# A change to a kernel

A Trainium2 kernel in raw Bass. Each change is traced through the code before it is run; then its result is given, and at the end why.

## The inputs

From the reference program:

~~~python
D_MODEL = 2048
BATCH = 1
SEQ = 256
DEPTH = 1
CHUNK = 64
HEAD_DIM = 64
A_Q_HEADS = D_MODEL // 2 // HEAD_DIM
A_KV_HEADS = A_Q_HEADS // 8
A_GROUP = A_Q_HEADS // A_KV_HEADS
A_WINDOW = 128
A_WINDOW_CHUNKS = A_WINDOW // CHUNK
B_HEADS = D_MODEL // 2 // HEAD_DIM
B_LEFT_CHUNKS = 8
B_REL_CLIP = 256
T5_BUCKETS = 32
T5_MAX_DIST = 128
D_FF = -(-8 * D_MODEL // (3 * 256)) * 256
A_QW = A_Q_HEADS * HEAD_DIM
A_KVW = A_KV_HEADS * HEAD_DIM
B_W = B_HEADS * HEAD_DIM
IN_COLS = A_QW + 2 * A_KVW + 3 * B_W + 2 * D_MODEL
EPS = 1e-6
NEG = -1e30
kernel_name = 'hybrid_swa_sink_chunk_relbias_block'
_drawn_inputs = setup_inputs
def setup_inputs(seed: int = 0) -> dict:
    key = jax.random.key(seed)
    ks = jax.random.split(key, 17)
    def nrm(k, shape, scale):
        return jax.random.normal(k, shape, jnp.float32) * scale
    return {
        'x': nrm(ks[0], (BATCH, SEQ, D_MODEL), 1.0),
        'norm_mix_g': 1.0 + nrm(ks[1], (DEPTH, D_MODEL), 0.02),
        'w_in': nrm(ks[2], (DEPTH, D_MODEL, IN_COLS), D_MODEL ** -0.5),
        'q_norm_a': 1.0 + nrm(ks[3], (DEPTH, HEAD_DIM), 0.02),
        'k_norm_a': 1.0 + nrm(ks[4], (DEPTH, HEAD_DIM), 0.02),
        'sink_a': nrm(ks[5], (DEPTH, A_Q_HEADS), 1.0),
        't5_bias': nrm(ks[6], (T5_BUCKETS, A_Q_HEADS), 0.3),
        'q_norm_b': 1.0 + nrm(ks[7], (DEPTH, HEAD_DIM), 0.02),
        'k_norm_b': 1.0 + nrm(ks[8], (DEPTH, HEAD_DIM), 0.02),
        'rel_bias_b': nrm(ks[9], (DEPTH, B_HEADS, 2 * B_REL_CLIP + 1), 0.3),
        'w_branch_a': nrm(ks[10], (DEPTH, A_QW, D_MODEL), A_QW ** -0.5),
        'w_branch_b': nrm(ks[11], (DEPTH, B_W, D_MODEL), B_W ** -0.5),
        'w_out': nrm(ks[12], (DEPTH, D_MODEL, D_MODEL), D_MODEL ** -0.5),
        'norm_ffn_g': 1.0 + nrm(ks[13], (DEPTH, D_MODEL), 0.02),
        'w_ffn_gate': nrm(ks[14], (DEPTH, D_MODEL, D_FF), D_MODEL ** -0.5),
        'w_ffn_up': nrm(ks[15], (DEPTH, D_MODEL, D_FF), D_MODEL ** -0.5),
        'w_ffn_down': nrm(ks[16], (DEPTH, D_FF, D_MODEL), D_FF ** -0.5),
    }
def setup_inputs(seed=0):
    import zlib
    import numpy as np
    out = dict(_drawn_inputs(seed))
    spreads = {}
    factors = {'norm_mix_g': 8.0,
     'q_norm_a': 8.0,
     'k_norm_a': 8.0,
     'sink_a': 8.0,
     'q_norm_b': 8.0,
     'k_norm_b': 8.0,
     'norm_ffn_g': 3.788}
    for name, (base, spread) in spreads.items():
        noise = np.random.default_rng([zlib.crc32(name.encode()), seed]).standard_normal(out[name].shape)
        drawn = base * np.exp(spread * noise) if base else spread * noise
        out[name] = __import__('jax').numpy.asarray(drawn.astype(out[name].dtype))
    for name, factor in factors.items():
        out[name] = (out[name] * factor).astype(out[name].dtype)
    return out
~~~

## The kernel

This version passes the check below. Parts that the changes do not touch are left out, as marked.

~~~python
from contextlib import ExitStack
import numpy as np
import concourse.bass as bass
from concourse import mybir
F32 = mybir.dt.float32
F32R = mybir.dt.float32r
ACT = mybir.ActivationFunctionType
ALU = mybir.AluOpType
AX = mybir.AxisListType
P = 128
COLS = 512
GROUP = COLS // P
HD = 64
PIECE_KT = 2
CHUNK_KT = 4
RAW_SLOTS = 4
SPLIT_SLOTS = 4
BIAS_SLOTS = 4
FF_BLOCKS = 4
DMA_RING = 2048
UNIT_KT = 4
UNIT = UNIT_KT * COLS
HI_SLOTS = 4
LO_SLOTS = 3
QUAD_SLOTS = 6
Q_STEPS = 48
B_STEPS = 24
B_QUADS = 5
EPS = 1e-6
NEG = -1e30
# ... lines 31 to 37 stand in the diff
    def __init__(self, kind, n, weight, row0, col0, cols, kts, lhs, kt0, pair):
        self.kind = kind
        self.n = n
        self.first = n == 0
        self.weight, self.row0, self.col0, self.cols = weight, row0, col0, cols
        self.kts, self.pieces = kts, kts // PIECE_KT
        self.lhs, self.kt0 = lhs, kt0
        self.pair = pair
        self.piece0 = 0
        self.chunk0 = 0
        self.set = None
        self.slot = 0
        self.done = 0
        self.prev = self.before = None
def plan(d, qa, kva, qb):
    kt = d // P
    kb = qa // P
    jobs = []
    turn = [0]
    def job(kind, n, weight, row0, col0, cols, kts, lhs, kt0, pair=None):
        if pair is None:
            pair = turn[0]
            turn[0] ^= 1
        jobs.append(Job(kind, n, weight, row0, col0, cols, kts, lhs, kt0, pair))
        return jobs[-1]
    b0 = qa + 2 * kva
    ga0 = b0 + 3 * qb
    job("qk", 0, "w_in", 0, 0, COLS, kt, "x", 0)
    job("kv", 0, "w_in", 0, qa, 2 * kva, kt, "x", 0)
    front = len(jobs)
    for n in range(2, d // COLS):
        job("ga", n, "w_in", 0, ga0 + n * COLS, COLS, kt, "x", 0, 0)
    for n in range(2):
        job("gb", n, "w_in", 0, ga0 + d + n * COLS, COLS, kt, "x", 0, 0)
    after = len(jobs)
# ... lines 73 to 95 left out
        j.before = last_of.get(j.pair)
# ... lines 97 to 110 left out
class Panel:
    def __init__(self, n, kind, col, kts, prev):
        self.n, self.kind, self.col, self.kts, self.prev = n, kind, col, kts, prev
# ... lines 114 to 119 left out
    def add_products(self):
# ... lines 121 to 123 left out
        rest = self.kts // UNIT_KT - 2
# ... lines 125 to 201 left out
def plan_panels(kt, ff_cols, d_cols, first_index, first_n):
    last_out = single("out", d_cols - 1, kt)
    panels = []
    def panel(kind, col, kts):
        panels.append(Panel(first_n + len(panels), kind, col, kts, panels[-1] if panels else None))
# ... lines 207 to 220 left out
    for p in panels:
        short = p.kind == "down" and p.col == 0 and p.kts < kt
# ... lines 223 to 261 left out
        p = load.panel
        return {"11": lambda: p.unit["M4"].index - 0.5, "12": lambda: p.unit["M7"].index,
                "22": lambda: p.index("M3", "M7"), "21": lambda: p.unit["M4"].index}.get(
                    load.name, lambda: p.unit[load.name].index)()
    for load in loads:
        slot = min(range(slots), key=lambda i: first_free[i] if held[i] is None else last_use(held[i]))
        load.slot = slot
        if held[slot] is not None:
            load.freed = ("sum", held[slot].panel) if held[slot].name == "11" else ("lo", last_use(held[slot]))
        held[slot] = load
        count[slot] += 1
        load.panel.slot[load.name] = slot
        load.panel.landed[load.name] = 16 * count[slot]
    freed = [("sum", load.panel) if load.name == "11" else ("lo", last_use(load)) for load in held]
    return loads, freed
def bucket_runs(buckets=32, max_dist=128):
    rel = np.arange(REL) - ORIGIN
    nb = buckets // 2
    exact = nb // 2
    n = np.abs(rel)
    large = exact + (np.log(np.maximum(n, 1) / exact) / np.log(max_dist / exact) * (nb - exact)).astype(np.int32)
    bucket = ((rel > 0) * nb + np.where(n < exact, n, np.minimum(large, nb - 1))).tolist()
    rising = [ORIGIN + 1, exact - 1, nb + 1, exact - 1]
    runs, i = [], 0
    while i < REL:
        if i == rising[0]:
            runs.append(tuple(rising))
            i += rising[1]
            continue
        count = next((c for c in range(1, REL - i) if bucket[i + c] != bucket[i]), REL - i)
        runs.append((i, count, bucket[i], 1))
# ... lines 293 to 299 stand in the diff
    NB = D // COLS
    QA, QB = w_branch_a.shape[1], w_branch_b.shape[1]
    KVA = (w_in.shape[2] - QA - 3 * QB - 2 * D) // 2
    HA = QA // HD
    KVH = KVA // HD
    PAIRS = QA // P
    NATT = 2 * PAIRS
    NH = COLS // HD
    NG = 2 * KT + 4
    HP = P // 2
    assert T == 2 and KVA == P and QA == QB and t5_heads.shape[0] == HA and S == 4 * HD
    jobs, after_branch = plan(D, QA, KVA, QB)
    PIECES = jobs[-1].piece0 + jobs[-1].pieces
    Q0 = jobs[2].piece0 - Q_STEPS
    HALVES = ((("qk", 1), ("qk", 2)), (("qk", 3), ("qk", 4)), (("qk", 5), ("v", 1)),
              (("ga", 0), ("ga", 1)))
    first_v, heads = plan_heads(KT, HALVES, Q0)
    q_units = [u for panel in heads for u in panel.order]
    q_loads, q_freed = plan_loads(q_units, [2 * RAW_SLOTS + 2 * slot + 2 for slot in range(RAW_SLOTS)] + [0, 1])
    last_q_slots = dict(zip(q_units[-10:], ((2, 2), (1, 0), (0, 1), (2, 2), (1, 0), (0, 1), (2, 2), (1, 0), (0, 1), (2, 2))))
    q_hi_free, q_lo_free = plan_splits(q_units, 0, Q0, 0, q_units[-8:], None, last_q_slots)
    B0 = after_branch.piece0 - B_STEPS
    gates, branches = plan_branch(KT, QA // P, B0, len(heads))
    b_units = [u for panel in branches for u in panel.order]
    b_loads, b_freed = plan_loads(b_units, [B0 - 2 * RAW_SLOTS + 2 * slot + 2 for slot in range(RAW_SLOTS)] + [B0 + 1])
    last_slots = dict(zip(b_units[-4:], ((3, 1), (2, 0), (0, 2), (3, 0))))
    b_hi_free, b_lo_free = plan_splits(b_units, B0, B0, B0 + 4, (), B0 + 4, last_slots)
    third_out, outs = plan_out(KT, len(heads) + len(branches), PIECES)
    last_out, panels = plan_panels(KT, w_ffn_gate.shape[2] // COLS, NB, PIECES + len(outs.order), outs.n + 1)
    units = outs.order + [u for panel in panels for u in panel.order]
    loads, _ = plan_loads(units, [PIECES - 2 * RAW_SLOTS + 2 * slot + 2 for slot in range(RAW_SLOTS)] + [0, 1])
# ... lines 331 to 335 left out
    assert PIECES % SPLIT_SLOTS == 0 and jobs[2].piece0 % SPLIT_SLOTS == 0 and B0 % SPLIT_SLOTS == 0
# ... lines 337 to 339 left out
    with ExitStack() as ctx:
        top = [nc.sbuf_base + (-nc.sbuf_base) % 64]
        def take(nbytes):
            offset = top[0]
            top[0] += nbytes + (-nbytes) % 32
            return offset
        def at(name, shape, dt, offset):
            return nc.alloc_sbuf_tensor_at(name, shape, dt, offset=offset)
        def sb(name, shape, dt=F32):
            return at(name, shape, dt, take(int(np.prod(shape[1:])) * 4))
        def sem(name):
            return ctx.enter_context(nc.semaphore(name))
        o_raw = take(RAW_SLOTS * CHUNK_KT * COLS * 4)
        raw = at("raw", [P, RAW_SLOTS, CHUNK_KT * COLS], F32, o_raw)
        o_oT_hi = take(KT * S * 4)
        oT_hi = at("oT_hi", [P, KT, S], F32R, o_oT_hi)
        o_w_hi = take(SPLIT_SLOTS * PIECE_KT * COLS * 4)
        w_hi = at("w_hi", [P, SPLIT_SLOTS, PIECE_KT * COLS], F32R, o_w_hi)
        o_oT_lo = take(KT * S * 4)
        oT_lo = at("oT_lo", [P, KT, S], F32R, o_oT_lo)
        o_w_lo = take(SPLIT_SLOTS * PIECE_KT * COLS * 4)
        w_lo = at("w_lo", [P, SPLIT_SLOTS, PIECE_KT * COLS], F32R, o_w_lo)
        quad = [at(f"quad{i}", [P, UNIT], F32, o_raw + i * UNIT * 4) for i in range(QUAD_SLOTS - 1)]
        quad.append(at(f"quad{QUAD_SLOTS - 1}", [P, UNIT], F32, o_oT_lo))
        u_hi = [at(f"u_hi{i}", [P, UNIT], F32R, o_w_hi + (i - 1) * UNIT * 4) for i in range(HI_SLOTS - 1)]
        u_lo = [at(f"u_lo{i}", [P, UNIT], F32R, o_w_lo + (i - 1) * UNIT * 4) for i in range(LO_SLOTS)]
        assert o_raw + (QUAD_SLOTS - 1) * UNIT * 4 <= o_w_hi - UNIT * 4 and o_oT_lo + UNIT * 4 <= o_w_lo - UNIT * 4
        o_xT_hi = take(KT * S * 4)
        o_xT_lo = take(KT * S * 4)
        xT_hi = at("xT_hi", [P, KT, S], F32R, o_xT_hi)
        xT_lo = at("xT_lo", [P, KT, S], F32R, o_xT_lo)
# ... lines 371 to 386 stand in the diff
        os_lo = at("os_lo", [P, 4, COLS], F32R, o_att + 4 * COLS * 4)
        o_sums = at("o_sums", [P, 4, COLS], F32, o_att + 4 * COLS * 4)
        o_blocks = at("o_blocks", [P, 4, COLS], F32, o_att)
        b_quad = quad[0:RAW_SLOTS] + [at(f"quad_b{RAW_SLOTS}", [P, UNIT], F32, o_att + 2 * UNIT * 4)]
        u_lo_b = at("u_lo_b", [P, UNIT], F32R, o_att + 3 * UNIT * 4)
        o_v = take(T * (QB + KVA) * 4)
        v_b = at("v_b", [P, T, QB], F32, o_v)
        v_a = at("v_a", [P, T, KVA], F32, o_v + T * QB * 4)
        t5_sb = at("t5_sb", [HA, t5_heads.shape[1]], F32, o_v)
        table_sb = at("table_sb", [HA, REL], F32, o_v + t5_heads.shape[1] * 4)
        o_bias = take(BIAS_SLOTS * 2 * 2 * P * 4)
        bias = at("bias", [P, BIAS_SLOTS, 2, 2 * P], F32, o_bias)
        bias_hi = at("bias_hi", [P, UNIT], F32R, o_bias)
        still = at("still", [P, P], F32, o_bias)
        u_hi_b = at("u_hi_b", [P, UNIT], F32R, o_v + UNIT * 4)
        h = at("h", [P, T, D], F32, o_v)
        fs_hi = at("fs_hi", [P, 4, COLS], F32R, o_v)
        fs_lo = at("fs_lo", [P, 4, COLS], F32R, o_v + 4 * COLS * 4)
        fs = at("fs", [P, 4, COLS], F32, o_v + 4 * COLS * 4)
        o_gate = take(T * D * 4)
        gate_a = [at(f"gate_a{n}", [P, T, COLS], F32, o_gate + place * T * COLS * 4) for n, place in enumerate((1, 0, 2, 3))]
        ms_lo = at("ms_lo", [P, 4, COLS], F32R, o_gate)
        ms = at("ms", [P, 4, COLS], F32, o_gate)
        xs_hi = at("xs_hi", [P, 4, COLS], F32R, o_gate)
        xs_lo = at("xs_lo", [P, 4, COLS], F32R, o_gate + 4 * COLS * 4)
        xs = at("xs", [P, 4, COLS], F32, o_gate + 4 * COLS * 4)
        part = at("part", [P, T, 2 * COLS], F32, o_gate)
        o_stage = take(4 * 2 * 3 * P * 4)
        prob = at("prob", [P, 2, 2, 3 * P], F32, o_stage)
        probT = at("probT", [P, 2, 2, 3 * P], F32, o_stage + 2 * 2 * 3 * P * 4)
        side_a = at("side_a", [P, T, COLS], F32, o_stage)
        side_b = at("side_b", [P, T, COLS], F32, o_stage + T * COLS * 4)
        staged = at("staged", [P, T, COLS], F32, o_stage + 2 * T * COLS * 4)
        evac = at("evac", [P, T, COLS], F32, o_stage)
        u_hi_stage = at("u_hi_stage", [P, UNIT], F32R, o_stage)
        b_m5 = at("b_m5", [P, GROUP, P], F32, o_stage + UNIT * 4)[:]
        u_hi.append(at(f"u_hi{HI_SLOTS - 1}", [P, UNIT], F32R, o_stage + T * COLS * 4))
        o_ms_hi = take(4 * COLS * 4)
        ms_hi = at("ms_hi", [P, 4, COLS], F32R, o_ms_hi)
# ... lines 426 to 434 stand in the diff
        x_rs = sb("x_rs", [P, T])
        h_ss = sb("h_ss", [P, T, NB])
        h_sum = sb("h_sum", [P, T])
        h_ms = sb("h_ms", [P, T])
        h_warm = sb("h_warm", [P, NB])
        h_rs = sb("h_rs", [P, T])
        q_ss = sb("q_ss", [P, T * NH])
        q_ms = sb("q_ms", [P, T * NH])
        q_rs = sb("q_rs", [P, T * NH])
        top_logit = sb("top_logit", [P, 2, 4])
        minus_top = sb("minus_top", [P, 2, 4])
        row_sum = sb("row_sum", [P, 2, 4])
        sink_gap = sb("sink_gap", [P, 2, 4])
        sink_exp = sb("sink_exp", [P, 2, 4])
        denom = sb("denom", [P, 2, 4])
        inv = sb("inv", [P, 2, 4])
        assert top[0] <= nc.sbuf_usable_end
        table = nc.dram_tensor("bias_table_a", [HA, REL], F32, kind="Internal").ap()
        bank = [ctx.enter_context(nc.psum_tensor(f"bank{i}", [P, COLS], F32)) for i in range(8)]
        S_BANK, T_BANK = 4, 6
        half_w_landed = [sem(f"half_w_landed{i}") for i in range(FINE_PIECES)]
        half_hi_ready = sem("half_hi_ready")
        half_x_hi_ready = sem("half_x_hi_ready")
        half_xT_ready = sem("half_xT_ready")
        first_landed = [sem(f"first_landed{i}") for i in range(KT // PIECE_KT)]
        landed = [sem(f"landed{i}") for i in range(RAW_SLOTS)]
        early_hi_ready = sem("early_hi_ready")
        early_lo_ready = sem("early_lo_ready")
        hi_ready = sem("hi_ready")
        lo_ready = sem("lo_ready")
# ... lines 465 to 471 stand in the diff
        h_landed = sem("h_landed")
        ident_ready = sem("ident_ready")
        masks_ready = sem("masks_ready")
        gq_ready = sem("gq_ready")
        table_made = sem("table_made")
        still_ready = sem("still_ready")
        pool_step = sem("pool_step")
        dve_step = sem("dve_step")
        x_ss_ready = sem("x_ss_ready")
        x_rs_ready = sem("x_rs_ready")
        h_ss_ready = sem("h_ss_ready")
        h_sum_ready = sem("h_sum_ready")
        h_rs_ready = sem("h_rs_ready")
        x_hi_ready = sem("x_hi_ready")
        scaled_ready = sem("scaled_ready")
        scaled_hi = sem("scaled_hi")
        xT_ready = sem("xT_ready")
        heads_ready = sem("heads_ready")
        q_ss_ready = sem("q_ss_ready")
        q_rs_ready = sem("q_rs_ready")
        heads_normed = sem("heads_normed")
        turned = sem("turned")
        qk_ready = sem("qk_ready")
        v_ready = sem("v_ready")
        scores_ready = sem("scores_ready")
        scores_read = sem("scores_read")
        top_ready = sem("top_ready")
        exp_ready = sem("exp_ready")
        prob_ready = sem("prob_ready")
        prob_turned = sem("prob_turned")
        probT_ready0 = sem("probT_ready0")
# ... lines 503 to 620 left out
        x_view = x[0].rearrange("(t p) d -> p t d", p=P)
        block = ctx.enter_context(nc.Block())
        @block.sync
        def _(sp):
            out_view = out[0].rearrange("(t p) d -> p t d", p=P)
            def quad_freed(freed):
                if freed[0] == "sum":
                    sp.wait_ge(sum_ready, sums(freed[1], "Z"))
                else:
                    sp.wait_ge(lo_ready, freed[1] + 1)
            def load_chunk(j, q):
                c = j.chunk0 + q
                slot = c % RAW_SLOTS
                if c < 2 * RAW_SLOTS:
                    sp.wait_ge(lo_ready, 2 * (c - RAW_SLOTS) + 2)
                elif c < 3 * RAW_SLOTS:
                    quad_freed(q_freed[slot])
                elif c < after_branch.chunk0:
                    sp.wait_ge(lo_ready, Q_STEPS + 2 * (c - RAW_SLOTS) + 2)
                elif c < after_branch.chunk0 + RAW_SLOTS:
                    quad_freed(b_freed[slot])
                else:
                    sp.wait_ge(lo_ready, Q_STEPS + B_STEPS + 2 * (c - RAW_SLOTS) + 2)
                w = weights[j.weight]
                rows = slice(j.row0 + q * CHUNK_KT * P, j.row0 + (q + 1) * CHUNK_KT * P)
                src = w[0, rows, bass.ds(j.col0, j.cols)].rearrange("(k p) n -> p k n", p=P)
                dst = raw[:, slot, 0:CHUNK_KT * j.cols].rearrange("p (k n) -> p k n", n=j.cols)
                sp.dma_start(dst, src).then_inc(landed[slot], 16)
            def load_first(j, k):
                width = PIECE_KT * P
                cs = slice(k * width, (k + 1) * width)
# ... lines 652 to 658 stand in the diff
                    sp.dma_start(dst[:, 1], src[:, 1]).then_inc(first_landed[k], 16)
                else:
                    sp.dma_start(dst, src).then_inc(first_landed[k], 16)
            def load_bias(i):
                b, n = i % 2, i // 2
                slot = i % BIAS_SLOTS
                if i >= BIAS_SLOTS:
                    sp.wait_ge(scores_read, i - BIAS_SLOTS + 1)
                if b:
                    src, pitch, origin = rel_bias_b, rel_bias_b.shape[2], (rel_bias_b.shape[2] - 1) // 2 - ORIGIN
                    parts = ((0, 0, 4 * HD), (HP, 0, 3 * HD))
                else:
                    src, pitch, origin = table, REL, 0
                    parts = ((0, 2 * HD, 2 * HD), (HP, HD, 2 * HD))
                for p0, key0, keys in parts:
                    rows = bass.AP(src.tensor, src.offset + 2 * n * pitch + origin + p0 + key0,
                                   [[1, HP], [pitch, 2], [1, keys]])
                    sp.dma_start(bias[p0:p0 + HP, slot, :, key0:key0 + keys], rows).then_inc(bias_landed[slot], 16)
            def load_quad(load):
                panel, name, slot, freed = load.panel, load.name, load.slot, load.freed
                if freed is None and panel.stage is q_stage:
                    if slot < RAW_SLOTS:
                        sp.wait_ge(lo_ready, 2 * RAW_SLOTS + 2 * slot + 2)
                elif freed is None and panel.stage is b_stage:
                    if slot < RAW_SLOTS:
                        sp.wait_ge(lo_ready, B0 - 2 * RAW_SLOTS + 2 * slot + 2)
                    else:
                        sp.wait_ge(piece_used, B0)
                elif freed is None:
                    if slot < RAW_SLOTS:
                        sp.wait_ge(lo_ready, PIECES - 2 * RAW_SLOTS + 2 * slot + 2)
                    else:
                        sp.wait_ge(piece_used, after_branch.piece0)
# ... lines 692 to 699 left out
                elif panel.kind == "gb":
                    w, row0, col0 = w_in, load.kt0 * P, QA + 2 * KVA + 3 * QB + D + panel.col * COLS
# ... lines 702 to 713 left out
                sp.dma_start(panel.stage.quad[slot][:].rearrange("p (k n) -> p k n", n=COLS), src).then_inc(panel.stage.landed[slot], 16)
# ... lines 715 to 720 left out
            def do_job(j):
# ... lines 722 to 733 left out
                for q in range(j.pieces // 2):
# ... lines 735 to 739 left out
                    if j is jobs[1] and q == 1:
                        for t in range(T):
                            sp.dma_start(x_rows[:, t, :], x_view[:, t, :]).then_inc(rows_landed, 16)
                    i = att_step(j, 2 * q, 4)
                    if i >= 0 and i // 2 < NATT:
                        if i == 0:
                            sp.wait_ge(table_stored, 16)
                            sp.wait_ge(masks_ready, 1)
                        load_bias(i // 2)
            run(sp, do_job)
            for c, load in enumerate(loads):
                if c > 1:
                    load_quad(load)
                if c == H_AFTER:
                    sp.wait_ge(merged, NB)
                    sp.dma_start(h[:], x_view).then_inc(h_landed, 16)
# ... lines 756 to 758 left out
            sp.wait_ge(piece_used, last_gu.index("M3", "M7") + 1)
            sp.wait_ge(out_added0, 16 * (last.down - last.col))
            sp.wait_ge(out_added1, 16 * (last.down - last.col))
            sp.dma_start(part[:], out_view[:, :, cs]).then_inc(part_landed, 16)
            sp.wait_ge(tail_ready, 2)
            sp.dma_start(out_view[:, :, cs][:, :, 0:COLS], part[:, :, 0:COLS]).then_inc(out_stored, 16)
            sp.wait_ge(tail_ready, 3)
            sp.dma_start(out_view[:, 0, cs][:, COLS:], part[:, 0, COLS:]).then_inc(out_stored, 16)
            for q in range(2):
                right = slice(COLS + q * COLS // 2, COLS + (q + 1) * COLS // 2)
                sp.wait_ge(tail_ready, 4 + q)
                sp.dma_start(out_view[:, 1, cs][:, right], part[:, 1, right]).then_inc(out_stored, 16)
            sp.wait_ge(out_added0, 16 * last.down)
            sp.wait_ge(out_added1, 16 * last.down)
            sp.wait_ge(out_stored, 64)
        @block.gpsimd
        def _(pool):
# ... lines 776 to 786 left out
            for first, count, bucket, buckets in runs:
                src = t5_sb[:, bucket:bucket + buckets]
                nc.gpsimd.tensor_copy(table_sb[:, first:first + count],
                                      src if buckets == count else src.to_broadcast([HA, count])).then_inc(table_made, 1)
# ... lines 791 to 796 left out
            rsqrt(x_rs[:], x_ms[:], x_ss[:], D, T, x_rs_ready)
# ... lines 798 to 832 left out
            for panel in panels:
                sum_q(panel)
                if panel.i == 0:
                    store_h(NB - 1)
                    pool.wait_ge(h_sum_ready, 1)
                    rsqrt(h_rs[:], h_ms[:], h_sum[:], D, T, h_rs_ready)
# ... lines 839 to 843 left out
        def _(act):
            A = nc.scalar.activation
            def split_hi(j, k):
# ... lines 847 to 858 left out
                w = PIECE_KT * j.cols
# ... lines 860 to 865 left out
            def fine_piece_hi(j, k):
                kt = k * PIECE_KT
                dst = w_hi[:, k, 0:2 * COLS]
                src = raw[:, k // 2, k % 2 * PIECE_KT * COLS:(k % 2 + 1) * PIECE_KT * COLS]
                act.wait_ge(x_landed[k], 16)
                A(xT_hi[:, kt, :], x_turned[:, kt, :], ACT.Copy, scale=g_col[:, kt:kt + 1]).then_inc(half_x_hi_ready, 1)
                act.wait_ge(half_w_landed[k], 16)
                A(dst[:, 0:COLS], src[:, 0:COLS], ACT.Copy).then_inc(half_hi_ready, 1)
                A(xT_hi[:, kt + 1, :], x_turned[:, kt + 1, :], ACT.Copy, scale=g_col[:, kt + 1:kt + 2]).then_inc(x_hi_ready, 1)
                act.wait_ge(first_landed[k], 16)
                A(dst[:, COLS:], src[:, COLS:], ACT.Copy).then_inc(hi_ready, 1)
            def gained_to_hi(i):
                act.wait_ge(x_landed[i], 16)
                for c in range(2):
                    kt = 2 * i + c
                    ins = A(xT_hi[:, kt, :], x_turned[:, kt, :], ACT.Copy, scale=g_col[:, kt:kt + 1])
# ... lines 882 to 894 left out
            def turned_to_heads(n, kind, col):
# ... lines 896 to 898 left out
                for t in range(T):
                    if kind == "kv":
                        dst, kvs = kT_a[:, :, tokens(t)], KVH
                        scale = g_col[:, 2 * KT + 1:2 * KT + 2]
                    else:
# ... lines 904 to 908 left out
                        else:
                            scale = g_col[:, 2 * KT + 3:2 * KT + 4]
                    A(dst, bank[T_BANK + t][:, 0:kvs * P].rearrange("p (k s) -> p k s", k=kvs), ACT.Copy,
                      scale=scale).then_inc(qk_ready, 1)
            def head_out(n, t, src):
                if n:
                    act.wait_ge(heads_normed, n)
                cols = src.shape[1]
# ... lines 917 to 945 left out
                    copy_probT(i + 1)
            def gate_out(j):
                gate, ready = (gate_a, ga_ready) if j.kind == "ga" else (gate_b, gb_ready)
                act.wait_ge(piece_used, j.piece0 + j.pieces)
                out_of_psum(j, lambda t: gate[j.n][:, t, :], slice(0, COLS)).then_inc(ready, 1)
            def follow(j, k, pieces):
                if j.kind in ("ga", "gb") and k == (1 if (j.kind, j.n) == ("ga", 1) else 3):
                    gate_out(j)
                if j.kind == "ba" and k < 2:
                    open_early_gb(k)
                if j.kind == "bb" and k == (5 if pieces > 4 else 3):
                    turned_to_hi(j, mT_hi, j.n)
                if j.kind == "bb" and j.n == 2 and k == 0:
                    act.wait_ge(ms_summed, 1)
                    A(ms_hi[:], ms[:], ACT.Copy).then_inc(ms_hi_ready, 1)
            def exp_scores(i):
                s = i % 2
                act.wait_ge(top_ready, i + 1)
                for e in range(2):
                    for t in range(T):
                        v = scores_of(prob[:, s], e, t)
                        q = 2 * e + t
                        A(v, v, ACT.Exp, bias=minus_top[:, s, q:q + 1],
                          accum_out=row_sum[:, s, q:q + 1]).then_inc(exp_ready, 1)
                A(sink_exp[:, s, :], sink_gap[:, s, :], ACT.Exp).then_inc(exp_ready, 1)
            def copy_probT(i):
                act.wait_ge(prob_turned, i + 1)
                A(probT[:, i % 2, 0, :], bank[T_BANK][:, 0:3 * P], ACT.Copy).then_inc(probT_ready0, 1)
            def split_o(i):
                act.wait_ge(o_summed, i + 1)
                A(oT_hi[:, (i % 2) * PAIRS + i // 2, :], out_bank(i)[:, 0:S], ACT.Copy).then_inc(o_hi, 1)
# ... lines 977 to 987 stand in the diff
                if j is after_branch:
                    do_branch()
                for k in range(j.pieces):
                    if j.prev is None and k < FINE_PIECES:
                        fine_piece_hi(j, k)
                        continue
                    if j.prev is None:
                        gained_to_hi(k)
                    split_hi(j, k)
                    if j.prev is jobs[0] and k in (3, 5):
                        t = (3, 5).index(k)
                        act.wait_ge(rows_landed, 16 * T)
                        A(x_rows[:, t, :], x_rows[:, t, :], ACT.Square,
                          accum_out=x_ss[:, t:t + 1]).then_inc(x_ss_ready, 1)
                    if j in jobs[-3:-1] and k == 3:
                        early_unit_hi(jobs[-3:-1].index(j))
                    a = att_step(j, k, SPLIT_SLOTS)
                    if a % 4 == 3 and 0 <= a < B0 - ATT_PIECE0:
                        attend(a)
                    if j.prev is not None:
                        follow(j.prev, k, j.pieces)
                    if a % 4 == 3 and 0 <= a < B0 - ATT_PIECE0:
                        exp_scores(2 * (a // 4) + 2)
                    if a % 4 != 3 and 0 <= a < B0 - ATT_PIECE0:
                        attend(a)
            def unit_hi(u):
                panel, st, slot = u.panel, u.panel.stage, u.panel.slot[u.raw]
                if u.name in ("M5", "M6", "M4"):
                    act.wait_ge(sum_ready, sums(panel, {"M5": "P", "M6": "R", "M4": "Z"}[u.name]))
                elif u.name == "M7":
                    act.wait_ge(q_summed, 16 * (panel.n + 1))
# ... lines 1019 to 1022 left out
                if st is f_stage and u.hi == HI_SLOTS - 1:
                    act.wait_ge(xT_ready, KT // PIECE_KT + NB)
# ... lines 1025 to 1281 left out
        def _(dve):
# ... lines 1283 to 1290 left out
            def split_lo(j, k):
                p = j.piece0 + k
                dve.wait_ge(hi_ready, p + 1)
                w = PIECE_KT * j.cols
# ... lines 1295 to 1298 left out
            def fine_piece_lo(k):
                kt = k * PIECE_KT
                dve.wait_ge(half_x_hi_ready, k + 1)
                V.scalar_tensor_tensor(xT_lo[:, kt, :], x_turned[:, kt, :], g_col[:, kt:kt + 1], xT_hi[:, kt, :].bitcast(F32),
                                       ALU.mult, ALU.subtract).then_inc(half_xT_ready, 1)
                dve.wait_ge(x_hi_ready, k + 1)
                V.scalar_tensor_tensor(xT_lo[:, kt + 1, :], x_turned[:, kt + 1, :], g_col[:, kt + 1:kt + 2],
                                       xT_hi[:, kt + 1, :].bitcast(F32), ALU.mult, ALU.subtract).then_inc(xT_ready, 1)
            def gained_to_lo(i):
                dve.wait_ge(x_hi_ready, i + 1)
                for c in range(2):
                    kt = 2 * i + c
                    ins = V.scalar_tensor_tensor(xT_lo[:, kt, :], x_turned[:, kt, :],
                                                 g_col[:, kt:kt + 1], xT_hi[:, kt, :].bitcast(F32),
                                                 ALU.mult, ALU.subtract)
                ins.then_inc(xT_ready, 1)
            def scale_h(n, sets):
                dve.wait_ge(turned, sets)
                if n:
                    dve.wait_ge(xT_ready, KT // PIECE_KT + n)
                g0 = KT + n * GROUP
                for t in range(T):
                    ins = V.tensor_tensor(by_group(staged[:, t, :]), by_group(bank[T_BANK + t][:]),
                                          g_col[:, g0:g0 + GROUP, None].to_broadcast([P, GROUP, P]), ALU.mult)
# ... lines 1323 to 1406 left out
            def softmax_top(i):
# ... lines 1408 to 1414 left out
                for e in range(2):
                    for t in range(T):
                        q = 2 * e + t
                        tile = bias[:, i % BIAS_SLOTS, e, :] if t else bias[:, i % BIAS_SLOTS, e, P:2 * P]
                        start = NEG if b else sink[:, 2 * n + e:2 * n + e + 1]
# ... lines 1420 to 1427 left out
                else:
                    V.tensor_tensor(sink_gap[:, s, :].rearrange("p (e t) -> p e t", t=T),
                                    sink[:, 2 * n:2 * n + 2, None].to_broadcast([P, 2, T]),
# ... lines 1431 to 1439 left out
                        v = scores_of(prob[:, s], e, t)
                        V.tensor_scalar(v, v, inv[:, s, 2 * e + t:2 * e + t + 1], None, ALU.mult)\
                            .then_inc(prob_ready, 1)
            def copy_probT(i):
                dve.wait_ge(prob_turned, i + 1)
                V.tensor_copy(probT[:, i % 2, 1, :], bank[T_BANK + 1][:, 0:3 * P]).then_inc(probT_ready1, 1)
            def split_o(i):
                dve.wait_ge(o_hi, i + 1)
                at_kt = (i % 2) * PAIRS + i // 2
                V.tensor_tensor(oT_lo[:, at_kt, :], out_bank(i)[:, 0:S], oT_hi[:, at_kt, :].bitcast(F32),
                                ALU.subtract).then_inc(o_ready, 1)
            def attend(a):
                i = 2 * (a // 4)
                if a % 4 == 0:
                    if i < NATT:
                        softmax_top(i)
                        softmax_top(i + 1)
                    else:
                        split_o(i - 1)
                if a % 4 == 1:
                    if i:
                        split_o(i - 2)
                        split_o(i - 1)
                    softmax_scale(i)
                    if i == 0:
                        softmax_scale(1)
                if a % 4 == 2:
                    copy_probT(i)
                    if i:
                        softmax_scale(i + 1)
                if a % 4 == 3:
# ... lines 1471 to 1477 stand in the diff
                if j is after_branch:
                    do_branch()
                for k in range(j.pieces):
                    if j.prev is None and k < FINE_PIECES:
                        fine_piece_lo(k)
                    elif j.prev is None:
                        gained_to_lo(k)
                    split_lo(j, k)
                    if j is jobs[1]:
                        if k == 1:
                            x_block(0, 0, 0)
                        if k == 2:
                            x_block(1, 0, 1)
                        if k == 3:
                            x_block(3, 1, 1)
                        if k == 4:
                            x_block(2, 1, 0)
                            x_form(2)
                        if k == 5:
                            x_form(0)
                        if k == 6:
                            x_form(1)
                        if k == 7:
                            x_form(3)
                    if j.prev is None and k == 6:
                        for b in range(2):
                            V.tensor_scalar(gq[:, b:b + 1], g_col[:, 2 * KT + 2 * b:2 * KT + 2 * b + 1],
                                            float(HD) ** -0.5, None, ALU.mult).then_inc(gq_ready, 1)
                    if j in jobs[-3:-1] and k == 3:
                        early_unit_lo(jobs[-3:-1].index(j))
                    if j.prev is not None:
# ... lines 1509 to 1556 left out
            def x_block(form, group, t):
                V.tensor_tensor(by_group(blocks[:, form, :]), xT_hi[:, groups(group), tokens(t)].bitcast(F32),
                                xT_lo[:, groups(group), tokens(t)].bitcast(F32), ALU.add).then_inc(dve_step, 1)
                steps[0] += 1
            def x_form(form):
                dve.wait_ge(dve_step, steps[0])
                if form == 2:
                    ins = V.tensor_tensor(xs[:, 2, :], blocks[:, 0, :], blocks[:, 1, :], ALU.subtract)
                if form == 0:
                    ins = V.tensor_tensor(xs[:, 0, :], blocks[:, 1, :], blocks[:, 3, :], ALU.subtract)
                if form == 1:
                    ins = V.scalar_tensor_tensor(xs[:, 1, :], xs[:, 2, :], -1.0, blocks[:, 3, :], ALU.mult, ALU.subtract)
                if form == 3:
                    ins = V.tensor_tensor(xs[:, 3, :], xs[:, 1, :], blocks[:, 2, :], ALU.add)
# ... lines 1571 to 1634 left out
            def o_block(form, group, t, k0=0, k1=GROUP):
                kts = slice(group * GROUP + k0, group * GROUP + k1)
                V.tensor_tensor(by_group(o_blocks[:, form, :])[:, k0:k1], oT_hi[:, kts, tokens(t)].bitcast(F32),
                                oT_lo[:, kts, tokens(t)].bitcast(F32), ALU.add).then_inc(dve_step, 1)
# ... lines 1639 to 1720 left out
            def hidden_lo(panel):
                top = [bank[T_BANK + t][:] for t in range(T)]
                first = panel.block_slot == 0
                dve.wait_ge(rows_hi, T * NB + hidden_turned(panel) + (1 if first else T))
                if first:
# ... lines 1726 to 1733 left out
                for t in range(1 if first else T):
# ... lines 1735 to 1775 left out
            def first_unit(u):
# ... lines 1777 to 1799 left out
                if u.name == "M2":
                    dve.wait_ge(piece_used, last_out.unit[f"O{KT // UNIT_KT - 1}"].index + 1)
# ... lines 1802 to 1862 left out
        def _(pe):
# ... lines 1864 to 1882 left out
            def scores(i):
                b, n = i % 2, i // 2
                if i == 0:
                    pe.wait_ge(qk_ready, T * (3 * PAIRS // GROUP + 1))
# ... lines 1887 to 1891 left out
                for t in (1, 0):
                    for e in range(2):
                        rows = slice(e * HD, (e + 1) * HD)
                        keys = slice(0, (t + 1) * P)
                        k = qT[rows, 2 * PAIRS + n, keys] if b else kT_a[rows, 2 * n // (HA // KVH), keys]
                        dst = scores_bank(i, e)[:, 0:2 * P] if t else scores_bank(i, e)[:, 2 * P:3 * P]
                        ins = M(dst, qT[rows, b * PAIRS + n, tokens(t)], k, start=True, stop=True)
# ... lines 1899 to 1911 left out
            def values(i):
# ... lines 1913 to 1918 left out
                for e in range(2):
                    rows = slice(e * HD, (e + 1) * HD)
                    v, col = (v_b, (2 * n + e) * HD) if b else (v_a, 2 * n // (HA // KVH) * HD)
# ... lines 1922 to 1927 left out
            def operand_ready(j, kt):
                g = kt // GROUP
                if j.kind == "bb" and j.first and g == 0:
                    pe.wait_ge(o_ready, NATT)
            def multiply(j, k):
# ... lines 1933 to 1939 left out
                for q in range(PIECE_KT):
                    kt = k * PIECE_KT + q
# ... lines 1942 to 1955 left out
                for q in range(PIECE_KT):
                    kt = k * PIECE_KT + q
                    w = slice(q * j.cols, (q + 1) * j.cols)
                    for t in range(T):
                        sums = bank[2 * j.pair + t][:, 0:j.cols]
                        ins = M(sums, hi[:, j.kt0 + kt, tokens(t)], w_lo[:, p % SPLIT_SLOTS, w], start=False,
                                stop=kt == j.kts - 1)
                ins.then_inc(piece_used, 1)
            pe.wait_ge(still_ready, 1)
            spin(SPINS)
# ... lines 1966 to 2012 left out
            def rows_of(tiles, kt0, t):
                hi, lo = tiles
# ... lines 2015 to 2132 left out
            def left_ready(panel, group):
                if panel.kind == "gu":
                    pe.wait_ge(xT_ready, KT // PIECE_KT + group + 1)
# ... lines 2136 to 2159 left out
            def out_unit(u):
                pe.wait_ge(hi_ready, u.index + 1)
                first = 4 if u.panel is last_out else 2
# ... lines 2163 to 2167 left out
                for t in range(T):
                    ins = product(u, bank[first + t], *rows_of((mT_hi, mT_lo), u.kt0, t), u.kt0 == 0)
# ... lines 2170 to 2260 left out
                        half = COLS // 2
                        product(u, bank[T_BANK], *own(panel, u.kt0, 1), True, 0, half).then_inc(e_left_summed, 1)
                        pe.wait_ge(e_left_added, 1)
                        ins = product(u, bottom(panel), *own(panel, u.kt0, 1), False, half, half)
                    else:
                        ins = product(u, bottom(panel), *own(panel, u.kt0, 1), False)
                ins.then_inc(piece_used, 1)
            for u in outs.order:
                (out_unit if u.name[0] == "U" else outs_unit)(u)
                if u.name == "M2":
                    turn_set(last_bb)
                if u.name == "N3":
                    turn_h(0)
                if u.name == "U2":
                    turn_h(1)
            for u in panels[0].order:
                if u.name[0] == "O":
                    out_unit(u)
                else:
                    unit(u)
                if u.name == "M1":
                    turn_h(NB - 2)
                if u.name == "M2":
                    turn_h(NB - 1)
            for panel in panels[1:]:
                for u in panel.order:
                    unit(u)
                    if u.name == "M2" and panel.prev.kind == "gu":
                        turn_hidden(panel.prev)
_INS = ["x", "w_in", "rel_bias_b", "w_branch_a", "w_branch_b", "w_out",
        "w_ffn_gate", "w_ffn_up", "w_ffn_down"]
# ... lines 2292 to 2302 stand in the diff
    import concourse.bacc as bacc
# ... lines 2304 to 2310 stand in the diff
        args.append(nc.dram_tensor(f"in_{name}", a.shape, mybir.dt.from_np(a.dtype), kind="ExternalInput").ap())
    out = nc.dram_tensor("out", inputs["x"].shape, F32, kind="ExternalOutput").ap()
    build(nc, *args, out)
    r = run_bass_kernel_spmd(nc, [arrays], core_ids=[0])
    return r.results[0]["out"]
~~~

## The check

Each version is built for the chip and then run in the instruction-level simulator with its race detector on. The run must end, and the outputs must be finite and agree with the reference within bounds. A version can fail by a data race, a semaphore race, a deadlock, NaN or inf, wrong values, a read of memory that it has not written, or a refusal by the build. The simulator fills memory that was never written with NaN and refuses most reads of bytes that still belong to an earlier tile.

## Change 1, to the kernel above

~~~diff
--- before.py
+++ after.py
@@ -31,7 +31,7 @@
 REL = 384
 ACT_TAILS = ((28, 29, 30), (31,), (32,))
 DVE_TAILS = ((29, 30), (31,), (32,))
-SPINS = 10
+SPINS = 8
 FINE_PIECES = 3
 ORIGIN = 255
 class Job:
@@ -293,7 +293,7 @@
         i += count
     return runs
 def build(nc, x, w_in, rel_bias_b, w_branch_a, w_branch_b, w_out, w_ffn_gate, w_ffn_up, w_ffn_down,
-          xT, gains, t5_heads, out):
+          xT, head, t5_heads, out):
     _, S, D = x.shape
     T = S // P
     KT = D // P
@@ -371,16 +371,22 @@
         x21 = at("x21", [P, KT, S], F32, o_xT_hi)[:, 0:GROUP, P:2 * P]
         m5 = at("m5", [P, KT, S], F32, o_xT_hi)[:, 0:GROUP, P:2 * P]
         f21 = at("f21", [P, KT, S], F32, o_xT_lo)[:, 0:GROUP, P:2 * P]
+        ng = NG + HA + -(NG + HA) % 8
+        o_gains = take(ng * 4)
         o_att = take(2 * KT * S * 4)
+        assert o_att == o_gains + ng * 4
+        g_col = at("g_col", [P, ng], F32, o_gains)
+        sink = g_col[:, NG:NG + HA]
         qT = at("qT", [P, 3 * PAIRS, S], F32, o_att)
         kT_a = at("kT_a", [P, KVH, S], F32, o_att + 3 * PAIRS * S * 4)
         mT_hi = at("mT_hi", [P, KT, S], F32R, o_att)
         mT_lo = at("mT_lo", [P, KT, S], F32R, o_att + KT * S * 4)
-        x_rows = at("x_rows", [P, T, D], F32, o_att)
+        x_rows = at("x_rows", [P, T, D], F32, o_att + KT * S * 4)
         fT_hi = at("fT_hi", [P, KT, S], F32R, o_att)
         fT_lo = at("fT_lo", [P, KT, S], F32R, o_att + KT * S * 4)
         blocks = at("blocks", [P, 4, COLS], F32, o_att + 2 * PAIRS * S * 4)
-        x_turned = at("x_turned", [P, KT, S], F32, o_att + KT * S * 4)
+        x_turned = at("x_turned", [P, KT, S], F32, o_att)
+        first_x = at("first_x", [P, ng + PIECE_KT * S], F32, o_gains)
         q_m5 = at("q_m5", [P, GROUP, P], F32, o_att + (3 * PAIRS + KVH) * S * 4)[:]
         assert (3 * PAIRS + KVH) * S + GROUP * P <= 2 * KT * S
         os_hi = at("os_hi", [P, 4, COLS], F32R, o_att)
@@ -426,9 +432,7 @@
         gate_b = [at(f"gate_b{n}", [P, T, COLS], F32, (o_ms_hi if n < 2 else o_v) + n % 2 * T * COLS * 4) for n in range(NB)]
         m21 = sb("m21", [P, GROUP, P])
         ident = sb("ident", [P, P])
-        g_col = sb("g_col", [P, NG + HA])
         gq = sb("gq", [P, 2])
-        sink = g_col[:, NG:NG + HA]
         minus_half = sb("minus_half", [P, T * NH])
         x_ss = sb("x_ss", [P, T])
         x_ms = sb("x_ms", [P, T])
@@ -465,7 +469,6 @@
         piece_used = sem("piece_used")
         x_landed = [sem(f"x_landed{i}") for i in range(KT // PIECE_KT)]
         rows_landed = sem("rows_landed")
-        g_landed = sem("g_landed")
         t5_landed = sem("t5_landed")
         table_stored = sem("table_stored")
         bias_landed = [sem(f"bias_landed{i}") for i in range(BIAS_SLOTS)]
@@ -652,7 +655,10 @@
                 kts = slice(k * PIECE_KT, (k + 1) * PIECE_KT)
                 src = weights[j.weight][0, cs, bass.ds(j.col0, j.cols)].rearrange("(k p) n -> p k n", p=P)
                 dst = raw[:, k // 2, k % 2 * PIECE_KT * COLS:(k % 2 + 1) * PIECE_KT * COLS].rearrange("p (k n) -> p k n", n=COLS)
-                sp.dma_start(x_turned[:, kts, :], xT[k]).then_inc(x_landed[k], 16)
+                if k == 0:
+                    sp.dma_start(first_x[:], head).then_inc(x_landed[0], 16)
+                else:
+                    sp.dma_start(x_turned[:, kts, :], xT[k - 1]).then_inc(x_landed[k], 16)
                 if k < FINE_PIECES:
                     if k:
                         sp.dma_start(dst[:, 0], src[:, 0]).then_inc(half_w_landed[k], 16)
@@ -977,11 +983,9 @@
             last_gate = jobs[jobs.index(after_branch) - 1]
             first = jobs[0]
             act.dma_start(raw[:, 0, 0:COLS], weights[first.weight][0, 0:P, bass.ds(first.col0, COLS)]).then_inc(half_w_landed[0], 16)
-            act.dma_start(g_col[:], gains).then_inc(g_landed, 16)
             act.dma_start(t5_sb[:], t5_heads).then_inc(t5_landed, 16)
             act.wait_ge(ident_ready, 1)
             A(sink_gap[:, 0, :], ident[:, 0:4], ACT.Copy)
-            act.wait_ge(g_landed, 16)
             def do_job(j):
                 if j is jobs[2]:
                     do_heads()
@@ -1471,7 +1475,7 @@
                     if i + 2 == NATT:
                         split_o(i)
                     copy_probT(i + 1)
-            dve.wait_ge(g_landed, 16)
+            dve.wait_ge(x_landed[0], 16)
             def do_job(j):
                 if j is jobs[2]:
                     do_heads()
@@ -2292,11 +2296,13 @@
 def by_k_tile(x):
     s, d = x.shape
     return np.ascontiguousarray(x.T.reshape(d // (PIECE_KT * P), PIECE_KT, P, s).transpose(0, 2, 1, 3))
-def gain_columns(inputs):
+def gains_and_first(inputs, first):
     tiles = [inputs[name][0].reshape(-1, P).T for name in ("norm_mix_g", "norm_ffn_g")]
     pairs = [np.tile(inputs[name][0], 2)[:, None] for name in ("q_norm_a", "k_norm_a", "q_norm_b", "k_norm_b")]
     sink = [np.broadcast_to(inputs["sink_a"][0], (P, inputs["sink_a"].shape[-1]))]
-    return np.ascontiguousarray(np.concatenate(tiles + pairs + sink, axis=1))
+    gains = np.concatenate(tiles + pairs + sink, axis=1)
+    gains = np.pad(gains, ((0, 0), (0, -gains.shape[1] % 8)))
+    return np.ascontiguousarray(np.concatenate([gains, first.reshape(P, -1)], axis=1))
 def t5_by_head(inputs):
     return np.ascontiguousarray(inputs["t5_bias"].T)
 def kernel(**inputs):
@@ -2304,7 +2310,8 @@
     from concourse.bass_utils import run_bass_kernel_spmd
     nc = bacc.Bacc("TRN2", target_bir_lowering=False, num_devices=1, dynamic_dma_scratch_size=DMA_RING)
     arrays, args = {}, []
-    laid_out = {"xT": by_k_tile(inputs["x"][0]), "gains": gain_columns(inputs), "t5_heads": t5_by_head(inputs)}
+    xT = by_k_tile(inputs["x"][0])
+    laid_out = {"xT": np.ascontiguousarray(xT[1:]), "head": gains_and_first(inputs, xT[0]), "t5_heads": t5_by_head(inputs)}
     for name in _INS + list(laid_out):
         a = laid_out[name] if name in laid_out else np.ascontiguousarray(inputs[name])
         arrays[f"in_{name}"] = a
~~~

### Trace

1. The hunks, in order.
- `SPINS` goes from 10 to 8; it feeds `spin(SPINS)` on the tensor engine.
- `build` takes `head` in place of `gains`.
- New `o_gains` of `ng * 4` bytes just before `o_att`; `g_col` and `sink` move there. `x_rows` moves from `o_att` to `o_att + KT * S * 4`, and `x_turned` from that place to `o_att`. `first_x` spans gains plus the first piece of x. `blocks` stands in this hunk as context, unaltered.
- The old `g_col` and `sink` allocations are removed.
- Semaphore `g_landed` is removed.
- `load_first` at k = 0 loads `head` into `first_x`; later k load `xT[k - 1]`. Both count on `x_landed[k]`.
- The ACT queue loses the gains DMA and its wait on `g_landed`.
- DVE waits for `x_landed[0]` at 16 instead of `g_landed`.
- The host pads the gains and joins them with the first x piece; `xT` is passed without that piece.

2. Sizes. D = 2048 gives KT = 16; S = 256, T = 2, PAIRS = 1024/128 = 8, HA = 16, NG = 2·16 + 4 = 36. NG + HA = 52 and -52 % 8 = 4, so ng = 56, or 224 bytes. That is a multiple of 32, so `take` adds no padding and `assert o_att == o_gains + ng * 4` holds. The host pads 52 columns by 4 as well. `first_x` is [128, 56 + 512], and the host's `head` is 56 + 2·256 columns. The shapes agree.

3. Does `first_x` place each value under its name? Bytes 0 to 223 are `g_col`; the next 2048 bytes start at `o_att`, which is `x_turned[:, 0:2, :]`. `by_k_tile` gives each piece as [P, PIECE_KT, S], and `first.reshape(P, -1)` keeps that order. For k = 1 the source is `xT[0]` of the shortened array, the old piece 1; for k = 7 it is `xT[6]`, the last of seven. No index leaves the array.

4. Are the gains read before they land? On ACT, `fine_piece_hi(j, 0)` opens with `act.wait_ge(x_landed[k], 16)` at k = 0, ahead of the first `scale=g_col[...]`. One DMA carries both x and gains, and the Trainium skill's DMA page says the full 16 means all data landed. On DVE, `dve.wait_ge(x_landed[0], 16)` precedes its `do_job` calls. The earlier `A(sink_gap[:, 0, :], ident[:, 0:4], ACT.Copy)` reads `ident` only. Removing the `g_landed` waits leaves no printed read of `g_col` uncovered.

5. `g_col` now lives outside `o_att`, so `mT_hi`, `fT_hi` or `os_hi`, which begin at `o_att`, do not overwrite it. Nothing printed is placed at a negative offset from `o_att`. Its later readers, such as `scale_h`, therefore keep their data.

6. The map of `o_att`, in bytes from its start, after the change:
- `x_turned`: 0 to 16384.
- `x_rows`: KT·S·4 = 16384 up to 32768; row tile t = 0 takes 16384 to 24576 and t = 1 the rest.
- `blocks`: 2·PAIRS·S·4 = 16·1024 = 16384, length 4·512·4 = 8192, so 16384 to 24576.

`blocks` therefore covers exactly `x_rows[:, 0, :]`. Before the change it covered k-tiles 0 to 7 of `x_turned`, and `x_rows` lay at 0 to 16384. Are the lifetimes of the two now disjoint?

7. The writes of `x_rows`. SP, in `jobs[1]` at q = 1, issues `sp.dma_start(x_rows[:, t, :], x_view[:, t, :]).then_inc(rows_landed, 16)` for t = 0 and 1. ACT, in the job whose `prev` is `jobs[0]`, at k = 3 waits `rows_landed` at 32 and runs `A(x_rows[:, t, :], x_rows[:, t, :], ACT.Square, ...)` in place for t = 0; at k = 5 it does t = 1. Since `j.prev is None` marks the first job and `before` is the per-pair link, that job is `jobs[1]`.

8. The accesses of `blocks`. DVE, also in `jobs[1]`, calls `x_block(0, 0, 0)` after `split_lo` at k = 1, form 1 at k = 2, form 3 at k = 3 and form 2 at k = 4. `x_form(2)` reads blocks 0 and 1 at k = 4; forms 0, 1 and 3 follow through k = 7. Both users are thus active in the same job.

9. Is there an order between the DMA and `x_block`? `x_block` holds no wait. The `split_lo` before it waits `hi_ready` at p + 1: with `jobs[1].piece0` = 8 that is 10 at k = 1, 11 at k = 2 and 12 at k = 3. ACT raises those counts without having waited for `rows_landed`, since its wait at k = 3 comes after `split_hi(j, 3)`. So DVE writes blocks 0, 1 and 3 with nothing telling it that the rows have landed. On the other side, chunk 5 (q = 1 of `jobs[1]`) waits only for `lo_ready` ≥ 2·(5 − 4) + 2 = 4, far ahead of piece 9's block. Lines 735 to 739 are not given, but no printed wait holds the DMA until DVE has finished with `blocks`.

10. Could an unseen wait on SP rescue it? Were the rows delayed past the early blocks, they would land on blocks 0, 1 and 3, and the ACT Square at k = 3 would overwrite all four. ACT cannot pass k = 3 without the rows, and DVE at k = 4 needs piece 12's `hi_ready`, issued after that Square. `x_form(2)` then reads blocks 0 and 1 holding squares of x. The printed code preserves the blocks under no such order. Conversely, if the rows land early, DVE's blocks overwrite part of t = 0 beside the Square. DVE's writes at k = 1 to 3 and ACT's access to the same SBUF bytes also have no semaphore between them.

11. Remaining places. `qT` at 0 to 24576 now overlaps `x_turned` and half of `x_rows`; `do_heads` comes at `jobs[2]`, but its internals are left out. `SPINS` is an ordinary count whose body is not printed. The `g_col` DMA leaving the ACT queue adds no wait cycle: SP's first load needs no count in the printed lines.

12. Weighing. The gains, padding and semaphores hold. The one fault is the overlap of `blocks` with `x_rows[:, 0, :]`, certain by address. The row DMA and DVE's `x_block` writes at k = 1 to 3 are unordered on every schedule, so the race detector is expected to report that pair first. The forecast is a data race.

Verdict before the run: it fails with a data race (chance of passing: 4 in 100).

### Result

The version read memory that it had not written, or went out of bounds.

~~~text
RuntimeError: Attempt to read data for sbuf tensor x_turned_80 (id: 37) accessed memory that's potentially conflicting with
  - first_x_81 (line 347, 
~~~

## Trying a fix

The message refuses a read through `x_turned` because its bytes conflict with `first_x`; its line 347 stands beside `first_x`, and the rest is cut. At k = 0 the DMA writes `head` through `first_x`, 56 + 512 columns, but `fine_piece_hi` reads k-tiles 0 and 1 through `x_turned` and the gains through `g_col`. Both were separate tensors at those addresses, so equal addresses (step 3) do not suffice. The change's separate `first_x` set this off. One tensor has to own gains and x, with `g_col`, `sink` and `x_turned` as views of it; that keeps the joined load and mends the gain reads too. Separately, steps 6 to 10 hold: `blocks` lies on `x_rows[:, 0, :]`. It must move onto dead k-tiles 8 to 15, bytes 8192 to 16384.

~~~diff
--- before.py
+++ after.py
@@ -376,5 +376,6 @@
         o_att = take(2 * KT * S * 4)
         assert o_att == o_gains + ng * 4
-        g_col = at("g_col", [P, ng], F32, o_gains)
+        first_x = at("first_x", [P, ng + KT * S], F32, o_gains)
+        g_col = first_x[:, 0:ng]
         sink = g_col[:, NG:NG + HA]
         qT = at("qT", [P, 3 * PAIRS, S], F32, o_att)
@@ -385,7 +386,6 @@
         fT_hi = at("fT_hi", [P, KT, S], F32R, o_att)
         fT_lo = at("fT_lo", [P, KT, S], F32R, o_att + KT * S * 4)
-        blocks = at("blocks", [P, 4, COLS], F32, o_att + 2 * PAIRS * S * 4)
-        x_turned = at("x_turned", [P, KT, S], F32, o_att)
-        first_x = at("first_x", [P, ng + PIECE_KT * S], F32, o_gains)
+        blocks = at("blocks", [P, 4, COLS], F32, o_att + PAIRS * S * 4)
+        x_turned = first_x[:, ng:ng + KT * S].rearrange("p (k s) -> p k s", s=S)
         q_m5 = at("q_m5", [P, GROUP, P], F32, o_att + (3 * PAIRS + KVH) * S * 4)[:]
         assert (3 * PAIRS + KVH) * S + GROUP * P <= 2 * KT * S
@@ -657,5 +657,5 @@
                 dst = raw[:, k // 2, k % 2 * PIECE_KT * COLS:(k % 2 + 1) * PIECE_KT * COLS].rearrange("p (k n) -> p k n", n=COLS)
                 if k == 0:
-                    sp.dma_start(first_x[:], head).then_inc(x_landed[0], 16)
+                    sp.dma_start(first_x[:, 0:ng + PIECE_KT * S], head).then_inc(x_landed[0], 16)
                 else:
                     sp.dma_start(x_turned[:, kts, :], xT[k - 1]).then_inc(x_landed[k], 16)
~~~

Every load and read of gains and x now names one tensor, and no space is added. `blocks` leaves the row buffer; DVE has waited for `x_hi_ready` at 8 and finished its own reads before it writes there, so `x_turned` is dead. The new risk is `qT`, whose k-tiles 8 to 15 share those bytes: they are likely written in `do_heads`, after DVE's last form, but that rests on left-out lines. A pass is likely. Chance of passing: 83 in 100.

The patched version passed the check.

The pass confirms that views of one tensor end the refusal; the patched version was not run on a chip. That part only satisfies the check, with addresses and waits as before. Moving `blocks` removes a real overlap, though no run tested it alone. The safety against `qT`, and that nothing else reads `x_turned` by then, rested on left-out lines. "It must move onto dead k-tiles 8 to 15" is too strict: by the same printed waits k-tiles 0 to 7, bytes 0 to 8192, were dead too. "Every load" is too wide: `x_rows` and `h` are also loaded with x, from `x_view`. Nothing of the change is given up.

## Why change 1 failed

The deciding rule comes from the check: it refuses most reads, as one tensor, of bytes last written as another, even where address and layout agree. In the earlier passing kernel each load wrote `x_turned` and `g_col` under their own names, so writer and readers shared an owner.

By the code a chip reads the intended bytes through `x_turned` and `g_col`: the layouts match, and `act.wait_ge(x_landed[k], 16)` covers the landing, as the Trainium skill's DMA page says of the full 16. This refusal is therefore the checker's alone.

The trace in hindsight. Step 3 asked whether `first_x` puts each value "under its name", then tested only offsets and shapes. The check as stated refuses most reads of bytes that still belong to an earlier tile. Step 4 repeated the gap by closing the `g_col` read on landing order alone.

Step 12 was false in calling the `blocks` overlap "the one fault", and it also ranked wrongly. The `x_turned` read falls at k = 0 of the first job, ahead of any `jobs[1]` access, so the run stopped before the race could be met.

The `blocks` overlap in steps 6 to 10 is a second fault, and by the printed addresses a real one, though no run reported it: both ranges cover 16384 to 24576 with no printed order. It would matter on a chip. The patched version lacks it, because `blocks` then shares its bytes with k-tiles of `x_turned` that ACT and DVE have finished reading in the first job.

To carry over. When a write, such as a merged DMA, fills bytes that later code reads through separately allocated overlapping tensors, check that every reader is a view of the tensor that was last written there, besides checking offsets and waits. Then rank faults by which access the run must reach first.
